# A change to a kernel

A Trainium2 kernel in raw Bass. Each change is traced through the code before it is run; then its result is given, and at the end why.

## The inputs

From the reference program:

~~~python
D_MODEL = 2048
BATCH = 1
SEQ = 256
DEPTH = 1
DEC_BATCH = 1
DEC_SEQ = 64
PAST_LEN = 128
CHUNK = 64
WINDOW = 128
WIN_CHUNKS = WINDOW // CHUNK
HEAD_DIM = 64
ATTN_WIDTH = D_MODEL // 2
N_Q_HEADS = ATTN_WIDTH // HEAD_DIM
N_KV_HEADS = N_Q_HEADS // 4
GQA_GROUP = N_Q_HEADS // N_KV_HEADS
KV_WIDTH = N_KV_HEADS * HEAD_DIM
POOL_WINDOWS = (2, 4, 8, 16)
N_POOL_GROUPS = len(POOL_WINDOWS)
POOL_WIDTH = D_MODEL - ATTN_WIDTH
POOL_GROUP_WIDTH = POOL_WIDTH // N_POOL_GROUPS
POOL_HIST = max(POOL_WINDOWS) - 1
D_FF = 4 * D_MODEL
PLE_DIM = 256
IN_WIDTH = ATTN_WIDTH + 2 * KV_WIDTH + POOL_WIDTH + 2 * D_MODEL
NORM_EPS = 1e-6
MASK_VALUE = -1e30
kernel_name = "chunk_causal_swa_sink_pool_hybrid_step"
_drawn_inputs = setup_inputs
def setup_inputs(seed: int = 0) -> dict:
    key = jax.random.key(seed)
    ks = jax.random.split(key, 24)
    nrm = lambda k, shape, s=1.0: (jax.random.normal(k, shape, jnp.float32) * s)
    gain = lambda k, shape: 1.0 + 0.1 * jax.random.normal(k, shape, jnp.float32)
    return {
        'x_prompt': nrm(ks[0], (BATCH, SEQ, D_MODEL)),
        'x_sample': nrm(ks[1], (DEC_BATCH, DEC_SEQ, D_MODEL)),
        'cache_k': nrm(ks[2], (DEPTH, DEC_BATCH, WINDOW, N_KV_HEADS, HEAD_DIM)),
        'cache_v': nrm(ks[3], (DEPTH, DEC_BATCH, WINDOW, N_KV_HEADS, HEAD_DIM)),
        'state_pool': nrm(ks[4], (DEPTH, DEC_BATCH, POOL_HIST, POOL_WIDTH)),
        'p_prompt': nrm(ks[5], (DEPTH, BATCH, SEQ, PLE_DIM)),
        'p_sample': nrm(ks[6], (DEPTH, DEC_BATCH, DEC_SEQ, PLE_DIM)),
        'g_mix': gain(ks[7], (DEPTH, D_MODEL)),
        'w_in': nrm(ks[8], (DEPTH, D_MODEL, IN_WIDTH), D_MODEL ** -0.5),
        'attn_sinks': nrm(ks[9], (DEPTH, N_Q_HEADS), 0.5),
        'w_branch_a': nrm(ks[10], (DEPTH, ATTN_WIDTH, D_MODEL), ATTN_WIDTH ** -0.5),
        'pool_group_w': nrm(ks[11], (DEPTH, N_POOL_GROUPS, POOL_GROUP_WIDTH, POOL_GROUP_WIDTH), POOL_GROUP_WIDTH ** -0.5),
        'pool_scale': gain(ks[12], (DEPTH, POOL_WIDTH)),
        'w_branch_b': nrm(ks[13], (DEPTH, POOL_WIDTH, D_MODEL), POOL_WIDTH ** -0.5),
        'w_out': nrm(ks[14], (DEPTH, D_MODEL, D_MODEL), D_MODEL ** -0.5),
        'g_mlp': gain(ks[15], (DEPTH, D_MODEL)),
        'w_up': nrm(ks[16], (DEPTH, D_MODEL, D_FF), D_MODEL ** -0.5),
        'w_down': nrm(ks[17], (DEPTH, D_FF, D_MODEL), D_FF ** -0.5),
        'g_ple': gain(ks[18], (DEPTH, D_MODEL)),
        'w_ple_gate': nrm(ks[19], (DEPTH, D_MODEL, D_MODEL), D_MODEL ** -0.5),
        'w_ple_proj': nrm(ks[20], (DEPTH, PLE_DIM, D_MODEL), PLE_DIM ** -0.5),
        'g_ple_post': gain(ks[21], (DEPTH, D_MODEL)),
        'g_final': gain(ks[22], (D_MODEL,)),
    }
def setup_inputs(seed=0):
    import zlib
    import numpy as np
    out = dict(_drawn_inputs(seed))
    spreads = {}
    factors = {'attn_sinks': 8.0, 'g_ple': 4.642}
    for name, (base, spread) in spreads.items():
        noise = np.random.default_rng([zlib.crc32(name.encode()), seed]).standard_normal(out[name].shape)
        drawn = base * np.exp(spread * noise) if base else spread * noise
        out[name] = __import__('jax').numpy.asarray(drawn.astype(out[name].dtype))
    for name, factor in factors.items():
        out[name] = (out[name] * factor).astype(out[name].dtype)
    return out
~~~

## The kernel

This version passes the check below. Parts that the changes do not touch are left out, as marked.

~~~python
from contextlib import ExitStack, contextmanager
import concourse.bass as bass
from concourse import mybir
ALU = mybir.AluOpType
ACT = mybir.ActivationFunctionType
AX = mybir.AxisListType
F32 = mybir.dt.float32
F32R = mybir.dt.float32r
P = 128
D = 2048
SEQ, DEC = 256, 64
T = DEC + SEQ
CHUNK = 64
HD = 64
NH, NKV = 16, 4
FF = 4 * D
PLE = 256
POOL_W = (16, 8, 4, 2)
HIST = max(POOL_W) - 1
EPS = 1e-6
MASK = -1e30
KD = D // P
KA = KD // 2
KP = PLE // P
NPAIR = NKV * HD // P
QPP = KA // NPAIR
FB = 4
KF = FF // P // FB
TILES = 16
UNIT = TILES * P
HALF = UNIT // 2
RAW = 4
SPLIT = 4
BANKS = 4
AHEAD = 2
SPLIT_AFTER = (6, 12)
U_KV = 0
U_Q = U_KV + 2 * NPAIR
U_U = U_Q + KA
U_POOL = U_U + KA
U_MIX = U_POOL + 1
MIX = 6
U_OUT = U_MIX + KA * MIX
U_P0 = U_OUT + KD
U_MLP = U_P0 + 1
U_P1 = U_MLP + (FB - 1) * 2 * KF
U_LAST = U_P1 + 1
U_GATE = U_LAST + 2 * KF
UNITS = U_GATE + KD
C_U = U_U
C_POOL = U_POOL
C_MIX = C_POOL + KA
C_OUT = C_MIX + KA * 8
C_P0 = C_OUT + KD
C_MLP = C_P0 + KD // 2
C_P1 = C_MLP + (FB - 1) * 2 * KF
C_LAST = C_P1 + KD // 2
C_GATE = C_LAST + 2 * KF
assert RAW == 4 and not any(c % BANKS for c in (C_U, C_POOL, C_MIX, C_OUT, C_P0, C_MLP, C_P1, C_LAST, C_GATE))
KX = 3 * CHUNK + SEQ
NB = T // CHUNK
KEYS = 2 * CHUNK
def window(b):
    return 0 if b == 0 else CHUNK * (b + 1)
PL = 2 * HIST + T
PL_S, PL_P = HIST, 2 * HIST + DEC
GROUPS = [(b, p) for p in range(NPAIR) for b in range(NB)]
NG = len(GROUPS)
STEPS = NG + 3
U_STEP = U_Q + QPP
assert U_STEP + STEPS - 1 == U_POOL
DOUBLINGS = [POOL_W[c * P * len(POOL_W) // (KA * P)].bit_length() - 1 for c in range(KA)]
DOUBLED = [sum(DOUBLINGS[:c + 1]) for c in range(KA)]
@contextmanager
def fours(eng, first, end):
    with eng.Fori(0, (end - first) // 4, 1) as k:
        yield k * 4 + first
LAST_BLOCKS = (0, P, T - P)
LAST_NEW = (0, P, 2 * P)
NL = len(LAST_BLOCKS)
Y_PARTS = ((0, 2), (2, 6), (6, 11), (11, KD))
def small_ready(eng, used, full, u, n, o):
    if o % 4 == 3:
        eng.wait_ge(used, 2 * u + o // 4 + 1)
    else:
        eng.wait_ge(full, 6 * n + 3 * (o // 4) + o % 4 + 1)
def encoder_step(nc, x, cache_k, cache_v, hist, p_in, weights, gains, post_scale, sinks, alibi,
                 inv_count, ident_in, y, kv_prompt, kv_sample, pool_out):
    ctx = ExitStack()
    with ctx:
        def sb(name, cols, dt=F32, on=ctx):
            return on.enter_context(nc.sbuf_tensor(name, [P, cols], dt))
        def psum(name):
            return ctx.enter_context(nc.psum_tensor(name, [P, 512], F32))
        def sem(name):
            return ctx.enter_context(nc.semaphore(name))
# ... lines 97 to 101 left out
        kx = h[:, KA * T:KA * T + NPAIR * KX]
# ... lines 103 to 105 left out
            vt = sb("vt", NB * NPAIR * P, F32, early)
            bias = sb("bias", KA * KEYS, F32, early)
            prob = sb("prob", 3 * QPP * KEYS, F32, early)
            prob_t = sb("prob_t", 2 * QPP * P, F32, early)
            odd_sum = prob_t[:, 0:T]
            mx, neg, rs, es, rec = (sb(n, NG * QPP, F32, early) for n in ("mx", "neg", "rs", "es", "rec"))
        xb_hi, xb_lo = sb("xb_hi", KD * T, F32R), sb("xb_lo", KD * T, F32R)
        with ExitStack() as early:
            a_hi, a_lo = sb("a_hi", KA * T, F32R, early), sb("a_lo", KA * T, F32R, early)
            with ExitStack() as earlier:
                q = sb("q", 2 * KA * T, F32, earlier)
            b_hi, b_lo = sb("b_hi", KA * T, F32R, early), sb("b_lo", KA * T, F32R, early)
        e = sb("e", KD * T)
        p_raw = sb("p_raw", KP * T)
        p_hi, p_lo = sb("p_hi", KP * T, F32R), sb("p_lo", KP * T, F32R)
        e_sq = sb("e_sq", T)
        diag = sb("diag", NL * P)
        last_var, last_r = sb("last_var", NL), sb("last_r", NL)
        sb("unused", 4 * KA * T - KD * T - 3 * KP * T - T - NL * (P + 2))
        with ExitStack() as early:
# ... lines 126 to 128 left out
            icnt = sb("icnt", len(POOL_W) * HIST, F32, early)
            hst = sb("hst", KA * HIST, F32, early)
# ... lines 131 to 133 left out
        re = sb("re", T)
        tv = sb("tv", 2 * T)
        sq = sb("sq", 2 * T)
        sumsq, esum = sb("sumsq", T), sb("esum", T)
        r = sb("r", T)
        ones, ident = sb("ones", P), sb("ident", P)
        g_all = sb("g_all", 5 * KD)
        G_MIX, G_MLP, G_PLE, G_POST, G_FIN = range(5)
        pscale = sb("pscale", KA)
        sink = sb("sink", KA)
        def gain(g, c):
            return g_all[:, bass.ds(g * KD + c, 1)]
        def tt(c):
            return bass.ds(c * T, T)
        def duo(t, parity):
            return t[:, parity * T:(parity + 1) * T]
        def x_square(c):
            return duo(tv if c & 2 else sq, c % 2)
        acc = [psum(f"acc{i}") for i in range(BANKS)]
        s_ps, t_ps, o_ps, m_ps = psum("s_ps"), psum("t_ps"), psum("o_ps"), psum("m_ps")
        sums = (m_ps, s_ps)
        raw_in = [sem(f"raw_in{i}") for i in range(RAW)]
        hi_done = sem("hi_done")
        lo_done = sem("lo_done")
        used = sem("used")
        full = sem("full")
        taken = sem("taken")
        first_in = [sem(f"first_in{u}") for u in range(AHEAD)]
        x_in = [sem(f"x_in{i}") for i in range(4)]
        gains_in, const_in = sem("gains_in"), sem("const_in")
# ... lines 164 to 169 left out
        xh, xl = sem("xh"), sem("xl")
        xs = sem("xs")
        xadd, xodd = sem("xadd"), sem("xodd")
        n_mm = sem("n_mm")
        n_var = sem("n_var")
        n_first = sem("n_first")
        n_std = sem("n_std")
        n_r = sem("n_r")
        v_tr, v_copy = sem("v_tr"), sem("v_copy")
        q_zero = sem("q_zero")
        line_a = sem("line_a")
        line_s = sem("line_s")
        dbl = sem("dbl")
        p_d = sem("p_d")
        ph, pl = sem("ph"), sem("pl")
        bh = sem("bh")
        at_qk = sem("at_qk")
        at_s = sem("at_s")
        at_c = sem("at_c")
# ... lines 189 to 201 left out
        zero = sem("zero")
        eh, el = sem("eh"), sem("el")
        e_s, e_add = sem("e_s"), sem("e_add")
        uh, ul = sem("uh"), sem("ul")
        gs = sem("gs")
        gv = sem("gv")
        diag_done = sem("diag_done")
        spread = sem("spread")
        yv = sem("yv")
        CONSTS = 16 * 6
        block = ctx.enter_context(nc.Block())
        @block.sync
        def _(sp):
            def load(u, slot):
                nc.sync.dma_start(raw[:, slot * UNIT:(slot + 1) * UNIT],
                                  weights[bass.ds(u * P, P), :]).then_inc(raw_in[slot], 16)
            def load_half(u, half, done):
                cols = half * HALF
                nc.sync.dma_start(raw[:, u * UNIT + cols:u * UNIT + cols + HALF],
                                  weights[u * P:(u + 1) * P, cols:cols + HALF]).then_inc(done, 16)
            def load_x(i):
                part = slice(i * 4 * T, (i + 1) * 4 * T)
                nc.sync.dma_start(h[:, part], x[:, part]).then_inc(x_in[i], 16)
            nc.sync.dma_start(g_all[:, :], gains).then_inc(gains_in, 16)
            load_half(0, 0, first_in[0])
            load_x(0)
            load_x(1)
            load_half(0, 1, raw_in[0])
            load_x(2)
            load_x(3)
            load_half(1, 0, first_in[1])
            load_half(1, 1, raw_in[1])
            load(2, 2)
            for dst, src in ((pscale, post_scale), (sink, sinks), (icnt, inv_count), (ident, ident_in),
                             (hst, hist), (bias, alibi)):
                nc.sync.dma_start(dst[:, :], src).then_inc(const_in, 16)
            load(3, 3)
            with fours(sp, RAW, UNITS - UNITS % RAW) as u:
                for s in range(RAW):
                    sp.wait_ge(lo_done, 2 * u + (2 * s - 2 * RAW + 2))
                    load(u + s, s)
            for u in range(UNITS - UNITS % RAW, UNITS):
                sp.wait_ge(lo_done, 2 * (u - RAW) + 2)
                load(u, u % RAW)
        @block.gpsimd
        def _(pool):
            nc.gpsimd.memset(odd_sum, 0.0).then_inc(xodd, 1)
            for n in range(KD // 2):
                pool.wait_ge(xs, 2 * n + 2)
                pool.wait_ge(xodd, n + 1)
                nc.gpsimd.tensor_tensor(odd_sum, odd_sum, x_square(2 * n + 1), ALU.add).then_inc(xodd, 1)
            nc.gpsimd.memset(q[:, :], 0.0).then_inc(q_zero, 1)
            def probabilities(g):
                pool.wait_ge(at_r, g + 1)
                pg = prob[:, (g % 3) * QPP * KEYS:(g % 3 + 1) * QPP * KEYS].rearrange("p (c k) -> p c k", c=QPP)
                of = rec[:, g * QPP:(g + 1) * QPP].unsqueeze(2).broadcast_to([P, QPP, KEYS])
                nc.gpsimd.tensor_tensor(pg, pg, of, ALU.mult).then_inc(at_p, 1)
            for g in range(U_U - U_STEP - 1):
                probabilities(g)
            n = 0
            for c in range(KA):
                src = pline[:, (c % 2) * PL:(c % 2 + 1) * PL]
                pool.wait_ge(line_a, c + 1)
                pool.wait_ge(taken, C_U + c + 1)
                for k in range(DOUBLINGS[c]):
                    s = 1 << k
                    if k == 0 and c >= 2:
                        pool.wait_ge(p_d, 2 * c - 2)
                    if k == 1 and c:
                        pool.wait_ge(p_d, 2 * c)
                    dst = pacc[:, (n % 2) * PL:(n % 2 + 1) * PL]
                    if n:
                        pool.wait_ge(dbl, n)
                    nc.gpsimd.tensor_tensor(dst[:, 2 * s - 1:PL], src[:, 2 * s - 1:PL], src[:, s - 1:PL - s],
                                            ALU.add).then_inc(dbl, 1)
                    n += 1
                    src = dst
                if U_U - U_STEP - 1 + c < NG:
                    probabilities(U_U - U_STEP - 1 + c)
            for c in range(KD):
                pool.wait_ge(taken, (C_P0 if c < KD // 2 else C_P1 - KD // 2) + c + 1)
                if c:
                    pool.wait_ge(e_add, c)
                nc.gpsimd.tensor_tensor(e_sq[:, :], e[:, tt(c)], e[:, tt(c)], ALU.mult).then_inc(e_s, 1)
                pool.wait_ge(e_s, c + 1)
                nc.gpsimd.tensor_tensor(esum[:, :], esum[:, :], e_sq[:, :], ALU.add).then_inc(e_add, 1)
        @block.tensor
        def _(pe):
            def unit(u, parity, chunk, bank, depth, x_hi, x_lo, moving=None, ready=None, inner=False):
                for t in range(TILES):
                    o, k = divmod(t, depth)
                    half = t // 8
                    if t % 8 == 0:
                        pe.wait_ge(lo_done, 2 * u + (half + 1))
                    if k == 0 and not (isinstance(chunk, int) and chunk + o < BANKS):
                        pe.wait_ge(taken, chunk + (o - BANKS + 1))
                    if ready:
                        ready(o, k)
                    at = (2 * parity + half) * HALF + (t % 8) * P
                    out = acc[(bank + o) % BANKS][:, 0:T]
                    m = moving(o, k) if moving else k
                    nc.tensor.matmul(out, w_hi[:, at:at + P], x_hi[:, m * T:(m + 1) * T], start=k == 0, stop=False)
                    nc.tensor.matmul(out, w_hi[:, at:at + P], x_lo[:, m * T:(m + 1) * T], start=False, stop=False)
                    mm = nc.tensor.matmul(out, w_lo[:, at:at + P], x_hi[:, m * T:(m + 1) * T],
                                          start=False, stop=k == depth - 1)
                    if t % 8 == 7:
                        mm.then_inc(used, 1)
                    elif inner and k == depth - 1:
                        mm.then_inc(full, 1)
            def partition_sum(n, *sources):
                if n >= 2:
                    pe.wait_ge(n_var, n - 1)
                for i, src in enumerate(sources):
                    mm = nc.tensor.matmul(sums[n % 2][:, 0:T], ones[:, :], src,
                                          start=i == 0, stop=i == len(sources) - 1)
                mm.then_inc(n_mm, 1)
            def step(i):
                if 0 <= i - 3 < NG:
                    g = i - 3
                    b, p = GROUPS[g]
                    pe.wait_ge(at_tc, g + 1)
                    if g:
                        pe.wait_ge(at_l, g)
                    src = prob_t[:, (g % 2) * QPP * P:(g % 2 + 1) * QPP * P].rearrange(
                        "k (c s t) -> k c s t", c=QPP, s=2)
                    for side in range(2):
                        at = (b * NPAIR + p) * P + side * HD
                        out = o_ps[side * HD:(side + 1) * HD, 0:QPP * CHUNK].rearrange("d (c t) -> d c t", c=QPP)
                        mm = nc.tensor.matmul(out, vt[:, at:at + HD], src[:, :, side, :], start=True, stop=True)
                    mm.then_inc(at_o, 1)
                if 0 <= i - 2 < NG:
                    g = i - 2
                    pe.wait_ge(at_p, g + 1)
                    if g:
                        pe.wait_ge(at_tc, g)
                    for c in range(QPP):
                        at = ((g % 3) * QPP + c) * KEYS
                        mm = nc.tensor.transpose(t_ps[:, c * P:(c + 1) * P], prob[:, at:at + KEYS], ident[:, :])
                    mm.then_inc(at_t, 1)
                if i < NG:
                    b, p = GROUPS[i]
                    if i:
                        pe.wait_ge(at_s, i)
                    else:
                        pe.wait_ge(v_copy, 3)
                    if b == 0:
                        pe.wait_ge(taken, U_Q + (p + 1) * QPP)
                    kc = p * KX + window(b)
                    for c in range(QPP):
                        qc = ((p * QPP + c) * NB + b) * P
                        mm = nc.tensor.matmul(s_ps[:, c * KEYS:(c + 1) * KEYS], q[:, qc:qc + P],
                                              kx[:, kc:kc + KEYS], start=True, stop=True)
                    mm.then_inc(at_qk, 1)
            for u in range(U_KV, U_STEP):
                unit(u, u % 2, u, u % BANKS, KD, xa_hi, xa_lo,
                     ready=(lambda o, k: pe.wait_ge(xl, k + 1)) if u == 0 else None)
                if u == 2:
                    pe.wait_ge(xadd, KD // 2)
                    pe.wait_ge(xodd, KD // 2 + 1)
                    partition_sum(0, sumsq[:, :], odd_sum)
            pe.wait_ge(taken, U_Q)
            pe.wait_ge(kv_cache, 32)
            pe.wait_ge(const_in, CONSTS)
            for n in range(NB * NPAIR):
                b, p = divmod(n, NPAIR)
# ... lines 367 to 369 left out
                if n % 4 == 3 or n == NB * NPAIR - 1:
                    mm.then_inc(v_tr, 1)
            for u in range(U_STEP, U_POOL):
                unit(u, u % 2, u, u % BANKS, KD, xa_hi, xa_lo)
                step(u - U_STEP)
            unit(U_POOL, U_POOL % 2, C_POOL, 0, 2, d_hi, d_lo, moving=lambda o, k: o // 2 * 2 + k,
                 ready=lambda o, k: pe.wait_ge(pl, o // 2 * 2 + k + 1), inner=True)
            step(STEPS - 1)
            with pe.Fori(0, KA // 2, 1) as j:
# ... lines 379 to 389 left out
            def embed(u, chunk):
                unit(u, u % 2, chunk, 0, KP, p_hi, p_lo, moving=lambda o, k: k,
                     ready=lambda o, k: pe.wait_ge(el, k + 1), inner=True)
            embed(U_P0, C_P0)
            pe.wait_ge(fa, 2 + KD)
            partition_sum(1, sumsq[:, :])
            def up_down(u0, c0, n, at, between=None):
                with fours(pe, 0, KF) as i:
                    for s in range(4):
                        unit(i + u0 + s, (at + s) % 2, i + c0 + s, s, KD, xa_hi, xa_lo,
                             ready=(lambda o, k: pe.wait_ge(fl, k + 1)) if s == 0 else None)
                if between:
                    between()
                with fours(pe, 0, KF) as i:
                    for s in range(4):
                        unit(i + u0 + (KF + s), (at + s) % 2, i + c0 + (KF + s), s, KF, xb_hi, xb_lo,
                             ready=(lambda o, k: pe.wait_ge(ul, n + (2 + k + 1))) if s == 0 else None)
# ... lines 407 to 409 left out
            def embedding_sum():
                pe.wait_ge(e_add, KD)
                partition_sum(2, esum[:, :])
            up_down(U_LAST, C_LAST, (FB - 1) * KF, U_LAST, embedding_sum)
            def gate(u, s, ready=None):
                unit(u + s, (U_GATE + s) % 2, u + (s + C_GATE - U_GATE), s, KD, xa_hi, xa_lo, ready=ready)
# ... lines 416 to 424 left out
            for i, at in enumerate(LAST_BLOCKS):
                mm = nc.tensor.matmul(m_ps[:, i:i + 1], sumsq[:, at:at + P], ones[:, 0:1], start=True, stop=True)
            mm.then_inc(n_mm, 1)
            pe.wait_ge(fs, 3 * KD)
            for i, at in enumerate(LAST_BLOCKS):
                last = (KD - 1) % 2 * T + at
                mm = nc.tensor.matmul(t_ps[:, i:i + 1], sq[:, last:last + P], ones[:, 0:1], start=True, stop=True)
            mm.then_inc(n_mm, 1)
            for i, at in enumerate(LAST_BLOCKS):
                pe.wait_ge(diag_done, i + 1)
# ... lines 435 to 454 left out
            def rounds(u, at):
                return 4 * u + (16 - 4 * (at % RAW))
            def ahead(u, at, halves=range(2)):
                split(u + AHEAD, at + AHEAD, halves)
            def root(n, var, out, cols=T):
                act.wait_ge(n_var, n + 1)
                nc.scalar.activation(out[:, 0:cols], var[:, 0:cols], ACT.Sqrt).then_inc(n_std, 1)
# ... lines 462 to 496 left out
            def step(i):
                if 0 <= i - 3 < NG:
                    g = i - 3
                    b, p = GROUPS[g]
                    act.wait_ge(at_o, g + 1)
                    dst = a_hi[:, :].rearrange("p (c t) -> p c t", c=KA)[:, p * QPP:(p + 1) * QPP,
                                                                         b * CHUNK:(b + 1) * CHUNK]
                    nc.scalar.activation(dst, o_ps[:, 0:QPP * CHUNK].rearrange("p (c t) -> p c t", c=QPP),
                                         ACT.Copy).then_inc(at_h, 1)
                if 0 <= i - 2 < NG:
                    g = i - 2
                    act.wait_ge(at_t, g + 1)
                    if g >= 2:
                        act.wait_ge(at_o, g - 1)
                    nc.scalar.activation(prob_t[:, (g % 2) * QPP * P:(g % 2 + 1) * QPP * P], t_ps[:, :],
                                         ACT.Copy).then_inc(at_tc, 1)
                if i < NG:
                    act.wait_ge(at_m, i + 1)
                    for c in range(QPP):
                        at = ((i % 3) * QPP + c) * KEYS
                        n = i * QPP + c
                        nc.scalar.activation(prob[:, at:at + KEYS], prob[:, at:at + KEYS], ACT.Exp,
                                             bias=neg[:, n:n + 1], accum_out=rs[:, n:n + 1])
                    mine = slice(i * QPP, (i + 1) * QPP)
                    nc.scalar.activation(es[:, mine], es[:, mine], ACT.Exp).then_inc(at_e, 1)
            def pool_high(c):
                act.wait_ge(p_d, 2 * c + 2)
                nc.scalar.activation(d_hi[:, tt(c)], duo(tv, c % 2), ACT.Copy).then_inc(ph, 1)
# ... lines 525 to 571 left out
            def finish(n, c, g, high, parity):
                square(n, parity)
                nc.scalar.activation(high[:, tt(c)], duo(tv, parity), ACT.Copy, scale=gain(g, c)).then_inc(fh, 1)
                nc.scalar.activation(h[:, tt(c)], duo(tv, parity), ACT.Copy).then_inc(hc, 1)
            def square(n, parity):
                act.wait_ge(fa, n + 1)
                nc.scalar.activation(duo(sq, parity), duo(tv, parity), ACT.Square).then_inc(fs, 1)
            def out_chunks(first, end):
                with fours(act, first, end) as i:
                    for s in range(4):
                        ahead(i + (U_OUT + s), U_OUT + s)
                        act.wait_ge(taken, i + (C_OUT + s + 1))
                        finish(i + s, i + s, G_MLP, xa_hi, s % 2)
# ... lines 585 to 591 left out
            def up(u0, c0, n, at):
                with fours(act, 0, KF) as i:
                    for s in range(4):
                        ahead(i + u0 + s, at + s)
                        act.wait_ge(taken, i + c0 + (s + 1))
                        act.wait_ge(ul, i + n + (s + 1))
                        nc.scalar.activation(duo(sq, s % 2), duo(tv, s % 2), ACT.Square)
                        nc.scalar.activation(xb_hi[:, bass.ds((i + s) * T, T)], duo(tv, s % 2),
                                             ACT.Square).then_inc(uh, 1)
# ... lines 601 to 608 left out
            def last_down(first, end):
                with fours(act, first, end) as i:
                    for s in range(4):
                        ahead(i + (U_LAST + KF + s), U_LAST + KF + s)
                        act.wait_ge(taken, i + (C_LAST + KF + s + 1))
                        finish(i + (KD + s), i + s, G_PLE, xa_hi, s % 2)
# ... lines 615 to 619 left out
            def gate(n, parity):
                act.wait_ge(taken, n + (C_GATE + 1))
                nc.scalar.activation(duo(tv, parity), duo(tv, parity), ACT.Sigmoid).then_inc(gs, 1)
                if isinstance(n, int) and n == KD - 1:
                    nc.scalar.activation(sg[:, 0:1], ones[:, 0:1], ACT.Sqrt)
                act.wait_ge(gv, 3 * n + 3)
                square(n + 2 * KD, parity)
                nc.scalar.activation(h[:, tt(n)], duo(tv, parity), ACT.Copy, scale=gain(G_FIN, n)).then_inc(hc, 1)
# ... lines 628 to 645 left out
        def _(dve):
            def split(u, at, halves=range(2)):
                for half in halves:
                    dve.wait_ge(hi_done, 2 * u + (half + 1))
                    dst = (2 * (at % 2) + half) * HALF
                    src = (at % RAW) * UNIT + half * HALF
                    nc.vector.tensor_tensor(w_lo[:, dst:dst + HALF], raw[:, src:src + HALF],
                                            w_hi[:, dst:dst + HALF], ALU.subtract).then_inc(lo_done, 1)
            def ahead(u, at, halves=range(2)):
                split(u + AHEAD, at + AHEAD, halves)
            def factor(n, var, out, cols=T):
                inverse_root(n, var, out, cols)
                newton(n, var, out, cols)
            def inverse_root(n, var, out, cols=T):
                dve.wait_ge(n_mm, n + 1)
                mean = nc.vector.tensor_scalar(var[:, 0:cols], sums[n % 2][:, 0:cols], 1.0 / D, EPS, ALU.mult, ALU.add)
                if n == 4:
                    mean.then_inc(n_first, 1)
                    dve.wait_ge(n_first, 1)
                    dve.wait_ge(n_mm, n + 2)
                    mean = nc.vector.scalar_tensor_tensor(out=var[:, 0:cols], in0=t_ps[:, 0:cols], scalar=1.0 / D,
                                                          in1=var[:, 0:cols], op0=ALU.mult, op1=ALU.add)
                mean.then_inc(n_var, 1)
                dve.wait_ge(n_std, n + 1)
                nc.vector.reciprocal(out[:, 0:cols], out[:, 0:cols]).then_inc(n_r, 1)
            def newton(n, var, out, cols=T):
                v, f = var[:, 0:cols], out[:, 0:cols]
                dve.wait_ge(n_r, 4 * n + 1)
                nc.vector.tensor_tensor(v, v, f, ALU.mult).then_inc(n_r, 1)
                dve.wait_ge(n_r, 4 * n + 2)
                nc.vector.scalar_tensor_tensor(out=v, in0=v, scalar=-0.5, in1=f,
                                               op0=ALU.mult, op1=ALU.mult).then_inc(n_r, 1)
                dve.wait_ge(n_r, 4 * n + 3)
                nc.vector.scalar_tensor_tensor(out=f, in0=v, scalar=1.5, in1=f,
                                               op0=ALU.add, op1=ALU.mult).then_inc(n_r, 1)
                dve.wait_ge(n_r, 4 * n + 4)
            def clear_sum(n):
                nc.vector.memset(sumsq[:, :], 0.0).then_inc(zero, 1)
                dve.wait_ge(zero, n + 1)
# ... lines 685 to 695 left out
            for c in range(KD):
                dve.wait_ge(xh, c + 1)
                nc.vector.scalar_tensor_tensor(out=xa_lo[:, tt(c)], in0=h[:, tt(c)], scalar=gain(G_MIX, c),
                                               in1=xa_hi[:, tt(c)], op0=ALU.mult, op1=ALU.subtract).then_inc(xl, 1)
                if c == 7:
                    split(0, 0, [1])
            split(1, 1)
            for c in range(0, KD, 2):
                dve.wait_ge(xs, c + 1)
                if c:
                    dve.wait_ge(xadd, c // 2)
                nc.vector.tensor_tensor(sumsq[:, :], sumsq[:, :], x_square(c), ALU.add).then_inc(xadd, 1)
                if c in SPLIT_AFTER:
                    ahead(SPLIT_AFTER.index(c), SPLIT_AFTER.index(c))
# ... lines 710 to 714 left out
            for n, line in enumerate((kx, vx)):
                for p in range(NPAIR):
# ... lines 717 to 720 left out
                    nc.vector.tensor_tensor(line[:, at + 3 * CHUNK:at + KX], acc[u][:, DEC:T], r[:, DEC:T],
                                            ALU.mult).then_inc(taken, 1)
                    if u == 0:
                        ahead(2, 2, [1])
                    if u == 3:
                        ahead(3, 3)
            clear_sum(0)
            def queries(u):
                dve.wait_ge(used, 2 * u + 2)
                at = (u - U_Q) * 2 * T
                for side in range(2):
                    rows = slice(side * HD, (side + 1) * HD)
                    ins = nc.vector.tensor_tensor(
                        q[rows, at:at + 2 * T].rearrange("p (b s t) -> p b s t", b=NB, s=2)[:, :, side, :],
                        acc[u % BANKS][rows, 0:T].rearrange("p (b t) -> p b t", b=NB),
                        r[rows, :].rearrange("p (b t) -> p b t", b=NB), ALU.mult)
                ins.then_inc(taken, 1)
                ahead(u, u)
            dve.wait_ge(q_zero, 1)
            for u in range(U_Q, U_STEP):
                queries(u)
            small = [0]
            def link(ins):
                small[0] += 1
                ins.then_inc(at_c, 1)
                dve.wait_ge(at_c, small[0])
            def step(i):
                if 0 <= i - 3 < NG:
                    g = i - 3
                    b, p = GROUPS[g]
                    dve.wait_ge(at_h, g + 1)
                    rows, cols = slice(p * QPP, (p + 1) * QPP), slice(b * CHUNK, (b + 1) * CHUNK)
                    nc.vector.tensor_tensor(a_lo[:, :].rearrange("p (c t) -> p c t", c=KA)[:, rows, cols],
                                            o_ps[:, 0:QPP * CHUNK].rearrange("p (c t) -> p c t", c=QPP),
                                            a_hi[:, :].rearrange("p (c t) -> p c t", c=KA)[:, rows, cols],
                                            ALU.subtract).then_inc(at_l, 1)
                if 0 <= i - 1 < NG:
                    g = i - 1
                    mine = slice(g * QPP, (g + 1) * QPP)
                    dve.wait_ge(at_e, g + 1)
                    link(nc.vector.tensor_tensor(rs[:, mine], rs[:, mine], es[:, mine], ALU.add))
                    nc.vector.reciprocal(rec[:, mine], rs[:, mine]).then_inc(at_r, 1)
                if i < NG:
                    b, p = GROUPS[i]
                    mine = slice(i * QPP, (i + 1) * QPP)
                    pg = prob[:, (i % 3) * QPP * KEYS:(i % 3 + 1) * QPP * KEYS]
                    pg3 = pg.rearrange("p (c k) -> p c k", c=QPP)
                    dve.wait_ge(at_qk, i + 1)
                    if i >= 3:
                        dve.wait_ge(at_t, i - 2)
                    nc.vector.scalar_tensor_tensor(
                        out=pg, in0=s_ps[:, :], scalar=HD ** -0.5,
                        in1=bias[:, p * QPP * KEYS:(p + 1) * QPP * KEYS], op0=ALU.mult, op1=ALU.add).then_inc(at_s, 1)
                    dve.wait_ge(at_s, i + 1)
                    if b == 1:
                        link(nc.vector.memset(pg3[:, :, 0:CHUNK], MASK))
                    link(nc.vector.tensor_reduce(mx[:, mine], pg3, AX.X, ALU.max))
                    link(nc.vector.tensor_tensor(mx[:, mine], mx[:, mine], sink[:, p * QPP:(p + 1) * QPP], ALU.max))
                    link(nc.vector.tensor_scalar(neg[:, mine], mx[:, mine], -1.0, None, ALU.mult))
                    nc.vector.tensor_tensor(es[:, mine], sink[:, p * QPP:(p + 1) * QPP], neg[:, mine],
                                            ALU.add).then_inc(at_m, 1)
            def pool_mean(c):
                w = POOL_W[c // 2]
# ... lines 784 to 793 left out
                nc.vector.tensor_tensor(pfix[:, :], sums[:, PL_P:PL_P + HIST], icnt[:, g * HIST:(g + 1) * HIST],
                                        ALU.mult).then_inc(p_d, 1)
                dve.wait_ge(p_d, 2 * c + 1)
                nc.vector.tensor_tensor(out[:, DEC:DEC + HIST], pfix[:, :], line[:, PL_P:PL_P + HIST],
                                        ALU.subtract).then_inc(p_d, 1)
            def pool_low(c):
                dve.wait_ge(ph, c + 1)
                nc.vector.tensor_tensor(d_lo[:, tt(c)], duo(tv, c % 2), d_hi[:, tt(c)], ALU.subtract).then_inc(pl, 1)
            dve.wait_ge(const_in, CONSTS)
            for u in range(U_STEP, U_U):
                queries(u)
                step(u - U_STEP)
            for u in range(U_U, U_POOL):
                c = u - U_U
                dve.wait_ge(used, 2 * u + 2)
                if c >= 2:
                    dve.wait_ge(line_s, c - 1)
                line = pline[:, (c % 2) * PL:(c % 2 + 1) * PL]
                ps = acc[u % BANKS]
                nc.vector.tensor_tensor(line[:, PL_S:PL_S + DEC], ps[:, 0:DEC], r[:, 0:DEC], ALU.mult)
                nc.vector.tensor_tensor(line[:, PL_P:PL], ps[:, DEC:T], r[:, DEC:T], ALU.mult).then_inc(taken, 1)
                if c:
                    pool_mean(c - 1)
# ... lines 817 to 821 left out
            for c in range(KA):
# ... lines 823 to 830 left out
                nc.vector.scalar_tensor_tensor(out=b_lo[:, tt(c)], in0=acc[c % BANKS][:, 0:T],
                                               scalar=pscale[:, c:c + 1], in1=b_hi[:, tt(c)], op0=ALU.mult, op1=ALU.subtract).then_inc(taken, 1)
            ahead(U_POOL, U_POOL)
            step(STEPS - 1)
            with dve.Fori(0, KA // 2, 1) as jj:
                for g in range(2):
# ... lines 837 to 840 left out
                    for s in range(4):
                        dve.wait_ge(used, 2 * u + (2 * s + 2))
                        nc.vector.tensor_tensor(sg[:, tt(s)], acc[s][:, 0:T], r[:, :], ALU.mult).then_inc(taken, 1)
                        ahead(u + s, at + s)
                    for s in range(2):
                        dve.wait_ge(used, 2 * u + (2 * 4 + s + 1))
                        dve.wait_ge(ms, j * 4 + (s + 1))
                        nc.vector.tensor_tensor(sg[:, tt(s)], acc[s][:, 0:T], sg[:, tt(s)], ALU.mult).then_inc(taken, 1)
                    ahead(u + 4, at + 4)
                    for s in range(2):
                        dve.wait_ge(used, 2 * u + (2 * 5 + s + 1))
                        dve.wait_ge(ms, j * 4 + (2 + s + 1))
                        nc.vector.tensor_tensor(sg[:, tt(2 + s)], acc[2 + s][:, 0:T], sg[:, tt(2 + s)],
                                                ALU.mult).then_inc(taken, 1)
                        dve.wait_ge(taken, c0 + (6 + s + 1))
                        m = bass.ds((j * 2 + s) * T, T)
                        nc.vector.tensor_tensor(xb_hi[:, m], sg[:, tt(s)], sg[:, tt(2 + s)], ALU.add)
                        nc.vector.tensor_tensor(sg[:, tt(s)], sg[:, tt(s)], sg[:, tt(2 + s)], ALU.add).then_inc(mv, 1)
                        dve.wait_ge(mv, j * 2 + (s + 1))
                        nc.vector.tensor_tensor(xb_lo[:, m], sg[:, tt(s)], xb_hi[:, m], ALU.subtract).then_inc(ml, 1)
                    ahead(u + 5, at + 5)
            def residual(c, bank, out):
                nc.vector.tensor_tensor(out, h[:, tt(c)], acc[bank][:, 0:T], ALU.add).then_inc(taken, 1)
            def finish(n, c, g, high, low, parity):
                dve.wait_ge(fh, n + 1)
                nc.vector.scalar_tensor_tensor(out=low[:, tt(c)], in0=duo(tv, parity), scalar=gain(g, c),
                                               in1=high[:, tt(c)], op0=ALU.mult, op1=ALU.subtract).then_inc(fl, 1)
                add_square(n, parity)
            def add_square(n, parity):
                dve.wait_ge(fs, n + 1)
                dve.wait_ge(fa, n + 2)
                nc.vector.tensor_tensor(sumsq[:, :], sumsq[:, :], duo(sq, parity), ALU.add).then_inc(fa, 1)
            dve.wait_ge(h_in, 16)
            def out_chunks(first, end):
                with fours(dve, first, end) as i:
                    for s in range(4):
                        c = i + s
                        dve.wait_ge(used, 2 * i + (2 * (U_OUT + s) + 2))
                        dve.wait_ge(hc, c + 1)
                        residual(c, s, duo(tv, s % 2))
                        ahead(i + (U_OUT + s), U_OUT + s)
                        finish(c, c, G_MLP, xa_hi, xa_lo, s % 2)
# ... lines 883 to 887 left out
            def embed(u, n):
                for o in range(KD // 2):
                    small_ready(dve, used, full, u, 1 + n, o)
                    nc.vector.tensor_copy(e[:, tt(n * (KD // 2) + o)], acc[o % BANKS][:, 0:T]).then_inc(taken, 1)
                    if o % 4 == 3:
                        ahead(u, u, [o // 4])
# ... lines 894 to 896 left out
            def up(u0, c0, n, at):
                with fours(dve, 0, KF) as i:
                    for s in range(4):
                        dve.wait_ge(used, 2 * i + 2 * u0 + (2 * s + 2))
                        nc.vector.scalar_tensor_tensor(out=duo(tv, s % 2), in0=acc[s][:, 0:T], scalar=0.0,
                                                       in1=r[:, :], op0=ALU.max, op1=ALU.mult).then_inc(taken, 1)
                        ahead(i + u0 + s, at + s)
                        dve.wait_ge(uh, i + n + (s + 1))
                        m = bass.ds((i + s) * T, T)
                        nc.vector.tensor_tensor(xb_lo[:, m], duo(sq, s % 2), xb_hi[:, m], ALU.subtract).then_inc(ul, 1)
# ... lines 907 to 916 left out
            def last_down(first, end):
                with fours(dve, first, end) as i:
                    for s in range(4):
                        dve.wait_ge(used, 2 * i + (2 * (U_LAST + KF + s) + 2))
                        dve.wait_ge(hc, i + (KD + s + 1))
                        residual(i + s, s, duo(tv, s % 2))
                        ahead(i + (U_LAST + KF + s), U_LAST + KF + s)
                        finish(i + (KD + s), i + s, G_PLE, xa_hi, xa_lo, s % 2)
# ... lines 925 to 965 left out
def _tiles(w, np):
    i, o = w.shape
    return w.reshape(i // P, P, o // P, P).transpose(2, 1, 0, 3)
def _units(w, np):
    t = _tiles(w, np)
    per = TILES // t.shape[2]
    n = t.shape[0] // per
    return t.reshape(n, per, P, t.shape[2], P).transpose(0, 2, 1, 3, 4).reshape(n, P, UNIT)
def kernel(**inputs):
# ... lines 975 to 988 left out
    pg = a["pool_group_w"][0][::-1].reshape(len(POOL_W), 2, P, 2, P).transpose(2, 0, 3, 1, 4)
# ... lines 990 to 1003 left out
    def feature_major(s, p):
        t = np.concatenate([s, p]).T
        return np.ascontiguousarray(t.reshape(-1, P, T).transpose(1, 0, 2)).reshape(P, -1)
    def cols(v):
        return v.reshape(-1, P).T
    slope = np.power(np.float32(2.0), np.float32(-8.0) * np.arange(1, NH + 1, dtype=np.float32) / NH)
    dist = np.abs(CHUNK + np.arange(CHUNK)[:, None] - np.arange(KEYS)[None, :]).astype(np.float32)
    alibi = np.stack([-slope[hd] * dist for hd in heads]).astype(np.float32)
    alibi = alibi.reshape(KA, 2 * CHUNK, KEYS).transpose(1, 0, 2).reshape(P, KA * KEYS)
    count = np.minimum(np.array(POOL_W)[:, None], np.arange(1, HIST + 1)[None, :])
    inv_count = np.broadcast_to((1.0 / count).astype(np.float32).reshape(1, -1), (P, len(POOL_W) * HIST))
    sinks = a["attn_sinks"][0][heads].reshape(KA, 2)
    sinks = np.repeat(sinks[:, :, None], CHUNK, axis=2).reshape(KA, P).T
    def cached(c):
        return c[0, 0].reshape(KEYS, NKV * HD)[CHUNK:].T
# ... lines 1019 to 1033 left out
    for name, v in arrays.items():
        v = np.ascontiguousarray(v)
        sent[f"in_{name}"] = v
        args[name] = nc.dram_tensor(f"in_{name}", v.shape, mybir.dt.from_np(v.dtype), kind="ExternalInput").ap()
    for name, shape in outs.items():
        args[name] = nc.dram_tensor(f"out_{name}", shape, F32, kind="ExternalOutput").ap()
# ... lines 1040 to 1042 left out
    def rows(v):
        return v.T.reshape(1, 1, KEYS, NKV, HD)
# ... lines 1045 to 1051 left out
~~~

## The check

Each version is built for the chip and then run in the instruction-level simulator with its race detector on. The run must end, and the outputs must be finite and agree with the reference within bounds. A version can fail by a data race, a semaphore race, a deadlock, NaN or inf, wrong values, a read of memory that it has not written, or a refusal by the build. The simulator fills memory that was never written with NaN and refuses most reads of bytes that still belong to an earlier tile. The race detector takes semaphore waits and drains, with what follows from them, as order. Queue order serves between TensorE's matmuls and transposes, except in the row-tile case below; on another engine it does not order a compute instruction's write after an earlier compute instruction's read, whatever the distance. It also counts as data races, when nothing orders them, two engines on one PSUM bank and 32-partition quadrant, reads included; two matmuls from different row tiles of one tiling mode into one bank and quadrant; and two Pool instructions in which different Q7 cores both read or both write the same 16 partitions, the cores being counted from each operand's start partition. A wait on an engine's compute instruction covers its earlier compute instructions. Most reads of SBUF or PSUM bytes last written under another tensor's name are refused, padding included.

## Change 1, to the kernel above

~~~diff
--- before.py
+++ after.py
@@ -113,7 +113,7 @@
         with ExitStack() as early:
             a_hi, a_lo = sb("a_hi", KA * T, F32R, early), sb("a_lo", KA * T, F32R, early)
             with ExitStack() as earlier:
-                q = sb("q", 2 * KA * T, F32, earlier)
+                q = sb("q", KA * T, F32, earlier)
             b_hi, b_lo = sb("b_hi", KA * T, F32R, early), sb("b_lo", KA * T, F32R, early)
         e = sb("e", KD * T)
         p_raw = sb("p_raw", KP * T)
@@ -150,7 +150,10 @@
         def x_square(c):
             return duo(tv if c & 2 else sq, c % 2)
         acc = [psum(f"acc{i}") for i in range(BANKS)]
-        s_ps, t_ps, o_ps, m_ps = psum("s_ps"), psum("t_ps"), psum("o_ps"), psum("m_ps")
+        sm_ps = ctx.enter_context(nc.psum_tensor("sm_ps", [P, 2 * 512], F32))
+        s_ps, m_ps = sm_ps[:, 0:512], sm_ps[:, 512:1024]
+        scores = (s_ps, m_ps)
+        t_ps, o_ps = psum("t_ps"), psum("o_ps")
         sums = (m_ps, s_ps)
         raw_in = [sem(f"raw_in{i}") for i in range(RAW)]
         hi_done = sem("hi_done")
@@ -176,7 +179,6 @@
         n_std = sem("n_std")
         n_r = sem("n_r")
         v_tr, v_copy = sem("v_tr"), sem("v_copy")
-        q_zero = sem("q_zero")
         line_a = sem("line_a")
         line_s = sem("line_s")
         dbl = sem("dbl")
@@ -208,7 +210,7 @@
         diag_done = sem("diag_done")
         spread = sem("spread")
         yv = sem("yv")
-        CONSTS = 16 * 6
+        CONSTS = 16 * (4 + 8 * NPAIR)
         block = ctx.enter_context(nc.Block())
         @block.sync
         def _(sp):
@@ -232,10 +234,21 @@
             load_half(1, 0, first_in[1])
             load_half(1, 1, raw_in[1])
             load(2, 2)
-            for dst, src in ((pscale, post_scale), (sink, sinks), (icnt, inv_count), (ident, ident_in),
-                             (hst, hist), (bias, alibi)):
+            for dst, src in ((pscale, post_scale), (icnt, inv_count), (ident, ident_in), (hst, hist)):
                 nc.sync.dma_start(dst[:, :], src).then_inc(const_in, 16)
             load(3, 3)
+            for n in range(4 * NPAIR):
+                p, side, odd = n // 4, n // 2 % 2, n % 2
+                to, of = (slice(h * CHUNK, (h + 1) * CHUNK) for h in (odd, side))
+                at, half = p * QPP, QPP // 2
+                nc.sync.dma_start(
+                    bias[to, (at + side * half) * KEYS:(at + (side + 1) * half) * KEYS].rearrange(
+                        "t (c k) -> t c k", c=half),
+                    alibi[of, at * KEYS:(at + QPP) * KEYS].rearrange(
+                        "t (c o k) -> t c o k", c=half, o=2)[:, :, odd, :]).then_inc(const_in, 16)
+                nc.sync.dma_start(
+                    sink[to, at + side * half:at + (side + 1) * half],
+                    sinks[of, at:at + QPP].rearrange("t (c o) -> t c o", c=half)[:, :, odd]).then_inc(const_in, 16)
             with fours(sp, RAW, UNITS - UNITS % RAW) as u:
                 for s in range(RAW):
                     sp.wait_ge(lo_done, 2 * u + (2 * s - 2 * RAW + 2))
@@ -250,7 +263,6 @@
                 pool.wait_ge(xs, 2 * n + 2)
                 pool.wait_ge(xodd, n + 1)
                 nc.gpsimd.tensor_tensor(odd_sum, odd_sum, x_square(2 * n + 1), ALU.add).then_inc(xodd, 1)
-            nc.gpsimd.memset(q[:, :], 0.0).then_inc(q_zero, 1)
             def probabilities(g):
                 pool.wait_ge(at_r, g + 1)
                 pg = prob[:, (g % 3) * QPP * KEYS:(g % 3 + 1) * QPP * KEYS].rearrange("p (c k) -> p c k", c=QPP)
@@ -323,11 +335,11 @@
                     if g:
                         pe.wait_ge(at_l, g)
                     src = prob_t[:, (g % 2) * QPP * P:(g % 2 + 1) * QPP * P].rearrange(
-                        "k (c s t) -> k c s t", c=QPP, s=2)
+                        "k (s c t) -> k s c t", s=2, c=QPP)
                     for side in range(2):
                         at = (b * NPAIR + p) * P + side * HD
                         out = o_ps[side * HD:(side + 1) * HD, 0:QPP * CHUNK].rearrange("d (c t) -> d c t", c=QPP)
-                        mm = nc.tensor.matmul(out, vt[:, at:at + HD], src[:, :, side, :], start=True, stop=True)
+                        mm = nc.tensor.matmul(out, vt[:, at:at + HD], src[:, side, :, :], start=True, stop=True)
                     mm.then_inc(at_o, 1)
                 if 0 <= i - 2 < NG:
                     g = i - 2
@@ -347,10 +359,14 @@
                     if b == 0:
                         pe.wait_ge(taken, U_Q + (p + 1) * QPP)
                     kc = p * KX + window(b)
-                    for c in range(QPP):
-                        qc = ((p * QPP + c) * NB + b) * P
-                        mm = nc.tensor.matmul(s_ps[:, c * KEYS:(c + 1) * KEYS], q[:, qc:qc + P],
-                                              kx[:, kc:kc + KEYS], start=True, stop=True)
+                    for c in range(QPP // 2):
+                        two = p * QPP + 2 * c
+                        for side in range(2):
+                            rows = slice(side * HD, (side + 1) * HD)
+                            of = q[rows, :].rearrange("d (c t) -> d c t", c=KA)[:, two:two + 2,
+                                                                                b * CHUNK:(b + 1) * CHUNK]
+                            mm = nc.tensor.matmul(scores[side][:, c * KEYS:(c + 1) * KEYS], of,
+                                                  kx[rows, kc:kc + KEYS], start=True, stop=True)
                     mm.then_inc(at_qk, 1)
             for u in range(U_KV, U_STEP):
                 unit(u, u % 2, u, u % BANKS, KD, xa_hi, xa_lo,
@@ -727,16 +743,9 @@
             clear_sum(0)
             def queries(u):
                 dve.wait_ge(used, 2 * u + 2)
-                at = (u - U_Q) * 2 * T
-                for side in range(2):
-                    rows = slice(side * HD, (side + 1) * HD)
-                    ins = nc.vector.tensor_tensor(
-                        q[rows, at:at + 2 * T].rearrange("p (b s t) -> p b s t", b=NB, s=2)[:, :, side, :],
-                        acc[u % BANKS][rows, 0:T].rearrange("p (b t) -> p b t", b=NB),
-                        r[rows, :].rearrange("p (b t) -> p b t", b=NB), ALU.mult)
-                ins.then_inc(taken, 1)
+                nc.vector.tensor_tensor(q[:, (u - U_Q) * T:(u - U_Q + 1) * T], acc[u % BANKS][:, 0:T], r[:, :],
+                                        ALU.mult).then_inc(taken, 1)
                 ahead(u, u)
-            dve.wait_ge(q_zero, 1)
             for u in range(U_Q, U_STEP):
                 queries(u)
             small = [0]
@@ -769,8 +778,11 @@
                     if i >= 3:
                         dve.wait_ge(at_t, i - 2)
                     nc.vector.scalar_tensor_tensor(
-                        out=pg, in0=s_ps[:, :], scalar=HD ** -0.5,
-                        in1=bias[:, p * QPP * KEYS:(p + 1) * QPP * KEYS], op0=ALU.mult, op1=ALU.add).then_inc(at_s, 1)
+                        out=pg.rearrange("p (s k) -> p s k", s=2),
+                        in0=sm_ps[:, :].rearrange("p (s k) -> p s k", s=2)[:, :, 0:QPP // 2 * KEYS],
+                        scalar=HD ** -0.5,
+                        in1=bias[:, p * QPP * KEYS:(p + 1) * QPP * KEYS].rearrange("p (s k) -> p s k", s=2),
+                        op0=ALU.mult, op1=ALU.add).then_inc(at_s, 1)
                     dve.wait_ge(at_s, i + 1)
                     if b == 1:
                         link(nc.vector.memset(pg3[:, :, 0:CHUNK], MASK))
~~~

### Trace

1. The hunks in order.
 - `q` shrinks from `2 * KA * T` to `KA * T` columns.
 - `s_ps` and `m_ps` become halves of one `sm_ps` of 1024 fp32 columns. `scores` is new, and `t_ps` and `o_ps` are declared after them.
 - Semaphore `q_zero` goes.
 - `CONSTS` becomes `16 * (4 + 8 * NPAIR)`.
 - `sink` and `bias` are loaded by 16 permuting DMAs on `const_in`.
 - The Pool memset of `q` goes.
 - The PV operand is read as `(s c t)`.
 - The QK matmuls become 64-row matmuls into two banks.
 - `queries` writes all 128 rows once, and its wait on `q_zero` goes.
 - The DVE score read takes both banks in one instruction.

2. `q` size. Chunk `u - U_Q` runs 0 to 7, columns up to 8 * 320 = 2560 = KA*T. The QK view `"d (c t) -> d c t", c=KA` gives t = 320, and b = 4 reads columns 256:320. All in range. `b_hi` and `b_lo` reuse that space and still total 2*KA*T, so later addresses do not move and the total does not grow. Of these two, `q` now overlies only `b_hi`, a subset of the former overlap.

3. PSUM. Four `acc` banks, two for `sm_ps`, and `t_ps` and `o_ps` make eight. `sm_ps` starts after four full banks, so column 512 begins a bank. Each matmul output is 128 columns inside one half. `s_ps` and `m_ps` are now access patterns, and `sums[n % 2][:, 0:T]` and `m_ps[:, i:i + 1]` slice them as `kx` is sliced. The V transposes and their copy are left out, so which banks they use is not visible. `pe.wait_ge(v_copy, 3)` precedes step 0.

4. Constants count. NPAIR = 2, so n runs 0..7 with two DMAs each, 16, plus 4 (`pscale`, `icnt`, `ident`, `hst`) = 20 DMAs, 320. `CONSTS` = 16 * 20 = 320. The printed waits use `CONSTS`, the full total, so no partial completion can satisfy them. The SP issues all of them before its first `lo_done` wait, so no cycle arises. The generator variable `h` is local to the generator.

5. What layout do the scores have? Old: slot c, partition side*64+t. New: bank `side`, columns c'*128, stationary chunks `two`, `two + 1`, so the partition is odd*64+t and the chunk is 2c'+odd. The DVE view splits `sm_ps` into s = 2 of 512, takes 0:256, and puts it at slot side*2+c' of `pg`. Counts are 2*256 on output, `in0` and `in1`.

6. Does `bias` match? For n = 3: p = 0, side = 1, odd = 1; `to` = rows 64:128, `of` = rows 64:128; destination slots 2:4, source chunks 1 and 3. For n = 5: p = 1, side 0, odd 1; `to` = 64:128, `of` = 0:64; slots 4:6, source chunks 5 and 7. Both match slot side*2+c' holding chunk 2c'+odd. The eight (p, side, odd) blocks of 64 rows by 256 columns cover 128 by 1024, all of `bias`. `sink` gets the same permutation with 64 by 2 blocks covering 128 by 8. No unwritten byte is left, and no block overlaps another.

7. Are these DMAs legal? `bias` has contiguous 128-element runs and partitions only in dim 0. The `sinks` source has last-dim step 2. The Trainium skill's DMA page says a strided last dim lowers to one descriptor per element, which is slow; 128 elements are far below the 65,535 descriptor limit. Whether the builder wants an explicit permission for it, the Trainium skill does not say. This stays an open risk.

8. Softmax. `mx`, `neg`, `rs`, `es` and `rec` are per partition and slot. `sink[:, p * QPP:(p + 1) * QPP]` follows the same slots. The b == 1 mask covers keys 0:64 of all slots. Exp uses `n = i * QPP + c` per slot. All consistent.

9. PV. The transpose of slot (s, c') gives columns odd*64+t. Column index within `prob_t` = s*256 + c'*128 + odd*64 + t = s*256 + (2c'+odd)*64 + t. The new view `"k (s c t) -> k s c t", s=2, c=4` has exactly that form with c = chunk. `src[:, side, :, :]` is [128, 4, 64] against the same `out`. So `a_hi` and `a_lo` keep chunk order.

10. QK arithmetic. Old columns had zeros in the other side's 64 rows, so contracting only `rows` gives the same dot product. Side 0 uses q rows 0:64 with kx rows 0:64, side 1 rows 64:128 of both. Start partitions 0 and 64 are permitted row positions. The stationary operand is [64, 2, 64], 128 columns with a step of T between halves; later dims are element steps, so the chip can express it. Whether the builder takes a three-dimensional stationary operand is not printed; the moving operand in PV is already such a view.

11. Row tiles. The two sides are different row tiles of one mode. Do they meet in a bank? `scores[side]` ties side 0 to the first bank and side 1 to the second for every step, so never. The two single-matmul groups in a bank each have start and stop; the second's start clears bits, not data, and nothing accumulates afterwards. The increment sits on the last matmul, side 1, c = 1; the check counts a wait on it as covering the earlier ones, and the tensor page states that matmuls complete in program order.

12. `m_ps` reuse. It held partition_sum(0), read by the DVE in `inverse_root`. The first score write at step 0 waits `taken` >= U_Q + 4 = 8, incremented by a DVE multiply that follows that read and uses `r`. For step i, `pe.wait_ge(at_s, i)` follows the one DVE read of both banks. After attention, partition_sum(1) into `s_ps` is behind `fa`, and partition_sum(2) into `m_ps` is behind `n_var`; both are later DVE work than the step 9 read. No bank is touched by two engines unordered.

13. DVE operand. `in0` is the only PSUM tensor, `in1` is SBUF, and the pattern spans two banks. The Trainium skill's advanced details page allows one instruction to read several PSUM banks. Dim 0 steps one 1024-element row.

14. Removed ordering. `dve.wait_ge(q_zero, 1)` also put Pool's reads of `sq`/`tv` before later DVE writes. PE still waits `xodd` >= 9 before partition_sum(0), and the DVE waits `n_mm` >= 1 before `r`, so Pool's reads remain ordered. `q` is now written by the DVE alone; PE reads p = 0 after `taken` >= 8 and p = 1 after `taken` >= 12, which are units 4..7 and 8..11. The printed lines have no other `q_zero` user.

15. Middle and last trips. Step 5 runs at u = 13 with (b, p) = (0, 1): chunks 4..7, kc = KX + 0. Step 9: b = 4, window 320, columns 320:448 of KX = 448. In bounds.

16. Weighing. No race, cycle or layout error appears. The riskiest new access is the row-64 QK write into the `m_ps` half, closed by `mm = nc.tensor.matmul(scores[side][:, c * KEYS:(c + 1) * KEYS], of,` keeping each row tile in its own bank, with `pe.wait_ge(at_s, i)`. The residual doubt is a build refusal of the strided `sinks` DMA or the three-dimensional stationary operand. The forecast is a pass.

Verdict before the run: it passes the check (chance of passing: 77 in 100).

### Result

The version was refused by the build.

~~~text
ValueError: Your last dimension for in_sinks ap.ap=[[8, 64], [2, 2]] isn't contiguous! This results in O(n) DMAs for 1 element each. Fix or silence with `dma_start(..., allow_slow_non_contiguous=True)` or `with nc.allow_non_contiguous_dma(reason=...)`, which add [1, 1] padding
  line 1052, in kernel: encoder_step(nc, **args)
  line 215, in encoder_step: @block.sync
  line 249, in _: nc.sync.dma_start(
~~~

## Trying a fix

Step 7 left this open. The refused `in_sinks` pattern `[[8, 64], [2, 2]]` is 64 rows of KA = 8 columns, two elements at step 2, from `[:, :, odd]`. The permutation belongs in `kernel`, leaving one contiguous load. The `bias` DMAs end in contiguous 128-element runs.

~~~diff
--- before.py
+++ after.py
@@ -211,5 +211,5 @@
         spread = sem("spread")
         yv = sem("yv")
-        CONSTS = 16 * (4 + 8 * NPAIR)
+        CONSTS = 16 * (5 + 4 * NPAIR)
         block = ctx.enter_context(nc.Block())
         @block.sync
@@ -235,5 +235,5 @@
             load_half(1, 1, raw_in[1])
             load(2, 2)
-            for dst, src in ((pscale, post_scale), (icnt, inv_count), (ident, ident_in), (hst, hist)):
+            for dst, src in ((pscale, post_scale), (sink, sinks), (icnt, inv_count), (ident, ident_in), (hst, hist)):
                 nc.sync.dma_start(dst[:, :], src).then_inc(const_in, 16)
             load(3, 3)
@@ -247,7 +247,4 @@
                     alibi[of, at * KEYS:(at + QPP) * KEYS].rearrange(
                         "t (c o k) -> t c o k", c=half, o=2)[:, :, odd, :]).then_inc(const_in, 16)
-                nc.sync.dma_start(
-                    sink[to, at + side * half:at + (side + 1) * half],
-                    sinks[of, at:at + QPP].rearrange("t (c o) -> t c o", c=half)[:, :, odd]).then_inc(const_in, 16)
             with fours(sp, RAW, UNITS - UNITS % RAW) as u:
                 for s in range(RAW):
@@ -1025,5 +1022,5 @@
     count = np.minimum(np.array(POOL_W)[:, None], np.arange(1, HIST + 1)[None, :])
     inv_count = np.broadcast_to((1.0 / count).astype(np.float32).reshape(1, -1), (P, len(POOL_W) * HIST))
-    sinks = a["attn_sinks"][0][heads].reshape(KA, 2)
+    sinks = a["attn_sinks"][0][heads].reshape(NPAIR, QPP // 2, 2, 2).transpose(0, 3, 1, 2).reshape(KA, 2)
     sinks = np.repeat(sinks[:, :, None], CHUNK, axis=2).reshape(KA, P).T
     def cached(c):
~~~

The host now orders `sinks` as (p, side, c) by odd, so slot p * 4 + side * 2 + c, rows odd * 64 + t, holds chunk 2c + odd of that side, as the scores do. Five plain loads and eight `bias` loads make 13 increments, 208, equal to `CONSTS`. The array keeps its shape. The risk left is a fault that the refusal hid, in the three-dimensional stationary operand or in left-out uses of `s_ps` and `m_ps`. A pass is likelier. Chance of passing: 77 in 100.

The patched version was refused by the build.

~~~text
AssertionError: matmul: the stationary operand (lhsT) lowers to [[2560, 64], [320, 2], [1, 64]], which must be a [K, M] pattern with exactly one free dimension (got 3 dims including the partition dim); slice or rearrange lhsT so its free dims merge (the compiler back end: "RHS AP can only have one free dimension")
  line 1049, in kernel: encoder_step(nc, **args)
  line 297, in encoder_step: @block.tensor
  line 387, in _: step(u - U_STEP)
  line 365, in step: mm = nc.tensor.matmul(scores[side][:, c * KEYS:(c + 1) * KEYS], of,
~~~

### A second try, on top of the first

The first fault is gone: the build now passes the `sink` load and stops at a second one that it hid. The stationary operand `of` lowers to `[[2560, 64], [320, 2], [1, 64]]`: 64 rows of `q` with KA * T = 2560 columns, two chunks T = 320 apart, and 64 queries each. Because the two runs do not touch, they cannot merge into one free dimension. Change 1 set this off by storing `q` chunk by chunk while taking one block of two chunks as `of`. Steps 10 and 16 named this doubt. A repair can place the two 64-column runs side by side. `queries` can write them so, with the order pair, block, odd, query, which keeps one write per chunk, two matmuls per pair and the odd * 64 + t score rows. Splitting the matmul would add output partition tiles. The other printed stationary operands are plain column slices.

~~~diff
--- before.py
+++ after.py
@@ -361,6 +361,6 @@
                         for side in range(2):
                             rows = slice(side * HD, (side + 1) * HD)
-                            of = q[rows, :].rearrange("d (c t) -> d c t", c=KA)[:, two:two + 2,
-                                                                                b * CHUNK:(b + 1) * CHUNK]
+                            at = (two // 2 * NB + b) * P
+                            of = q[rows, at:at + P]
                             mm = nc.tensor.matmul(scores[side][:, c * KEYS:(c + 1) * KEYS], of,
                                                   kx[rows, kc:kc + KEYS], start=True, stop=True)
@@ -741,6 +741,9 @@
             def queries(u):
                 dve.wait_ge(used, 2 * u + 2)
-                nc.vector.tensor_tensor(q[:, (u - U_Q) * T:(u - U_Q + 1) * T], acc[u % BANKS][:, 0:T], r[:, :],
-                                        ALU.mult).then_inc(taken, 1)
+                m, odd = divmod(u - U_Q, 2)
+                nc.vector.tensor_tensor(
+                    q[:, m * 2 * T:(m + 1) * 2 * T].rearrange("p (b o t) -> p b o t", b=NB, o=2)[:, :, odd, :],
+                    acc[u % BANKS][:, 0:T].rearrange("p (b t) -> p b t", b=NB),
+                    r[:, :].rearrange("p (b t) -> p b t", b=NB), ALU.mult).then_inc(taken, 1)
                 ahead(u, u)
             for u in range(U_Q, U_STEP):
~~~

Each `of` is now 128 adjacent columns, [K, M] with one free dimension. Pair m and block b start at (m * 5 + b) * 128, so the last ends at 20 * 128 = 2560, the width of `q`. Chunks 0..3 stay in the first half, so the waits on `taken` of 8 and 12 still cover each p. Waits and semaphore counts are unchanged. What remains is a race or a bank conflict in left-out lines, which is less likely than a pass. Chance of passing: 82 in 100.

The patched version passed the check.

The pass confirms both repairs together: `sinks` permuted in `kernel`, and `q` stored by pair, block and odd chunk. The second refusal had already shown the build going past the `sink` load. No run tested each repair alone for its values, and the patched version was not run on a chip. The patch cures both faults for the check. It gives up the on-device permutation of `sink` and the plain row write in `queries`. The `bias` permutation could move to `alibi` on the host likewise.

## Why change 1 failed

Two rules decide the case, and both come from the build's messages. In raw Bass, as here, `dma_start` refuses a last dimension that is not contiguous unless the call or its context permits it. Without a DoubleRow `perf_mode`, a matmul's stationary operand must be [K, M] with one free dimension, so its column runs have to merge.

Before the change, `(sink, sinks)` was loaded with `src` whole, and `q[:, qc:qc + P]` was one run of columns.

On a chip. The build refuses this version, so no program exists and nothing reaches a chip.

The trace in hindsight. Step 7 found the operand and its cost, then set that cost against the descriptor limit and left the builder's permission open. The assumption left unchecked was that a legal but slow pattern would build without a flag, though no printed line gives one.

Step 10 named the second fault and then leaned on the moving operand of PV. That says nothing about the stationary side, where the kernel before the change had only plain column slices in its printed lines. That the encoding can express a pattern does not mean that the build takes it for this operand. Step 16 named both doubts and still forecast a pass; both came true, one after the other.

Step 12 misjudged a wait. `partition_sum(2, esum[:, :])` waits for `n_var` of only 1, a count that the mean of factor 0 gives before attention. That wait puts nothing after the step 9 read. What orders the write to `m_ps` is `pe.wait_ge(fa, 2 + KD)`, which stands earlier in the PE's program and waits for DVE work after that read, so the conclusion of step 12 stands.

The data order in steps 5, 6 and 9 holds: the patched version keeps it and passed.

To carry over. When a change puts a permutation into an access pattern, write out the [step, count] pairs. For a DMA in raw Bass, if the last step is above 1 and neither the call nor its context carries permission for it, expect the build to refuse it, however few elements it moves. For a stationary operand, check that the free dimensions merge into one. A view accepted as the moving operand is no evidence for it.
